# A change to a kernel

A Trainium2 kernel in raw Bass for eight cores. Each change is traced through the code before it is run; then its result is given, and at the end why.

## The inputs

From the reference program:

~~~python
D_MODEL = 1024
BATCH = 8
SEQ = 2048
DEPTH = 1
HEAD_DIM = 64
N_Q_HEADS = 8
N_KV_HEADS = 2
GROUP = N_Q_HEADS // N_KV_HEADS
WINDOW = 128
BLOCK = 128
ATTN_WIDTH = N_Q_HEADS * HEAD_DIM
KV_WIDTH = N_KV_HEADS * HEAD_DIM
CONV_CHANNELS = 512
CONV_GROUPS = 8
CONV_WIDTH = 31
N_BRANCHES = 2
Q_OFF = 0
K_OFF = Q_OFF + ATTN_WIDTH
V_OFF = K_OFF + KV_WIDTH
GLU_OFF = V_OFF + KV_WIDTH
GATE_OFF = GLU_OFF + 2 * CONV_CHANNELS
IN_WIDTH = GATE_OFF + N_BRANCHES * D_MODEL
D_FF = int(math.ceil(8 * D_MODEL / 3 / 256)) * 256
EPS = 1e-5
NEG = -1e30
kernel_name = "hybrid_swa_sink_conformer_conv_gated"
def setup_inputs(seed: int = 0) -> dict:
    key = jax.random.key(seed)
    ks = jax.random.split(key, 20)
    L, D, C = DEPTH, D_MODEL, CONV_CHANNELS
    nrm = lambda k, shape, fan_in: jax.random.normal(k, shape, jnp.float32) * fan_in ** -0.5
    gain = lambda k, shape: 1.0 + 0.01 * jax.random.normal(k, shape, jnp.float32)
    small = lambda k, shape: 0.01 * jax.random.normal(k, shape, jnp.float32)
    return {
        "x": jax.random.normal(ks[0], (BATCH, SEQ, D), jnp.float32),
        "g_mix_norm": gain(ks[1], (L, D)),
        "w_in": nrm(ks[2], (L, D, IN_WIDTH), D),
        "b_in": small(ks[3], (L, IN_WIDTH)),
        "sinks": 0.5 * jax.random.normal(ks[4], (L, N_Q_HEADS), jnp.float32),
        "conv_w": nrm(ks[5], (L, CONV_WIDTH, C), CONV_WIDTH),
        "conv_b": small(ks[6], (L, C)),
        "ln_g": gain(ks[7], (L, C)),
        "ln_b": small(ks[8], (L, C)),
        "w_attn_proj": nrm(ks[9], (L, ATTN_WIDTH, D), ATTN_WIDTH),
        "w_conv_proj": nrm(ks[10], (L, C, D), C),
        "b_conv_proj": small(ks[11], (L, D)),
        "w_out": nrm(ks[12], (L, D, D), D),
        "g_ffn_norm": gain(ks[13], (L, D)),
        "w_ffn_in": nrm(ks[14], (L, D, 2 * D_FF), D),
        "w_ffn_down": nrm(ks[15], (L, D_FF, D), D_FF),
        "g_final": gain(ks[16], (D,)),
    }
~~~

## The kernel

This version passes the check below. Parts that the changes do not touch are left out, as marked.

~~~python
from contextlib import ExitStack
import numpy as np
import concourse.bass as bass
import concourse.mybir as mybir
from concourse.bass_utils import run_bass_kernel_spmd
F32 = mybir.dt.float32
BF16 = mybir.dt.bfloat16
I32 = mybir.dt.int32
AF = mybir.ActivationFunctionType
ALU = mybir.AluOpType
NCORES = 8
D = 1024
T = 2048
NTT = 16
NTG = 4
HD = 64
NQH = 8
ATTN_W = 512
CC = 512
CW = 31
Q_OFF = 0
K_OFF = 512
V_OFF = 640
GLU_OFF = 768
GATE_OFF = 1792
IN_W = 3840
DFF = 2816
NFF = 22
EPS = 1e-5
SCALE = HD ** -0.5
FF_GROUPS = [5, 5, 6, 6]
NRING = 14
MORD = [(c, g) for c in range(3) for g in range(2)] + [(c, 2) for c in range(3)] + [(3, g) for g in range(3)] \
    + [(c, 3) for c in range(4)] + [(c, g) for c in range(4, 8) for g in range(4)]
FORD = [(f, g) for f in range(2) for g in range(3)] + [(f, 3) for f in range(2)] \
    + [(f, g) for f in range(2, NFF) for g in range(4)]
NORMS = {n: 8 + n for n in range(8)}
NMW = 24
NRW = NMW + 2 * NFF
class Arena:
    def __init__(self, t, nbytes):
        self.t = t
        self.nbytes = nbytes
        self.off = 0
    def region(self, nbytes):
        o = self.off
        self.off += (nbytes + 31) // 32 * 32
        assert self.off <= self.nbytes, self.off
        return o
    def f32(self, off, n):
        assert off % 4 == 0 and off + 4 * n <= self.nbytes, (off, n)
        return self.t[:, off // 4: off // 4 + n]
    def bf16(self, off, n):
        assert off % 4 == 0 and n % 2 == 0 and off + 2 * n <= self.nbytes, (off, n)
        return self.t[:, off // 4: off // 4 + n // 2].bitcast(BF16)
    def i32(self, off, n):
        return self.t[:, off // 4: off // 4 + n].bitcast(I32)
def build_program():
    nc = bass.Bass("TRN2", target_bir_lowering=False)
    stack = ExitStack()
    def din(name, shape):
        return nc.dram_tensor(name, list(shape), F32, kind="ExternalInput").ap()
# ... lines 63 to 79 left out
    out_d = nc.dram_tensor("out", [T, D], F32, kind="ExternalOutput").ap()
    z_d = nc.dram_tensor("z_scratch", [4, 128, 32 + T], BF16, kind="Internal").ap()
    ARENA_BYTES = 211968
    arena_t = stack.enter_context(nc.sbuf_tensor("arena", [128, ARENA_BYTES // 4], F32))
    A = Arena(arena_t, ARENA_BYTES)
    GBC = A.region(4096)
    IDENT = A.region(256)
    IDF = A.region(64 * 4)
    ONES = A.region(256)
    NROW = 50
    CST = A.region(64 * 4)
    BVBC = A.region(128 * 4)
    SINK = A.region(8 * 4)
    SSO = A.region(48 * 4)
    RSTDO = A.region(48 * 4)
    EPSB = A.region(32)
    EM = A.region(64)
    MH = A.region(32)
    WCOL = A.region(16 * 8 * 4)
    DEN = A.region(16 * 4)
    JUNK = A.region(32)
    HT = A.region(32768)
    AC = A.region(32768)
    WAB = A.region(28672)
    XR = A.region(16384)
    XN = A.region(8192)
    QKVZ = A.region(4096 + 4096 + 4160 + 4352)
    QT1 = A.region(4096)
    ZS = A.region(17408)
    WS = A.region(8192)
    PT = A.region(8192 + 3072)
    TN = A.region(4096)
    LNR = A.region(8192 + 4096 + 4096 + 4096 + 4096)
# ... lines 113 to 127 left out
    hT = A.bf16(HT, 8 * T).rearrange("p (c t) -> p c t", c=8)
    attnT = A.bf16(AC, 4 * T).rearrange("p (c t) -> p c t", c=4)
    convT = A.bf16(AC + 16384, 4 * T).rearrange("p (c t) -> p c t", c=4)
    wqkv = A.bf16(WAB, 8 * 768).rearrange("p (k m) -> p k m", k=8)
# ... lines 132 to 138 left out
    ZPAD = 32
    zT = A.bf16(QKVZ + 12352, 2 * 512).rearrange("p (c t) -> p c t", c=2)
    zpad = A.bf16(QKVZ + 12352 + 2048, 4 * 32).rearrange("p (c t) -> p c t", c=4)
    ZSW = 544
# ... lines 143 to 163 left out
    def mT(c):
        return (mTa if c < 4 else mTb)[:, c % 4, :]
# ... lines 166 to 168 left out
    x2 = [A.f32(o, 1024) for o in x2_off]
    xn_f = A.bf16(HT, 1024)
    lo_f = A.f32(HT + 4096, 512)
    actT = A.bf16(XR, 6 * T).rearrange("p (f t) -> p f t", f=6)
    wd_sb = [A.bf16(o, 6 * 1024).rearrange("p (f n) -> p f n", f=6) for o in (ZS, LNR)]
    sgt = A.f32(LNR + 12288, 2 * 512).rearrange("p (b t) -> p b t", b=2)
    ps_t = stack.enter_context(nc.psum_tensor("ps", [128, 8 * 512], F32))
    ps = [ps_t[:, 512 * i:512 * (i + 1)] for i in range(8)]
# ... lines 177 to 179 left out
    R_CB, R_LG, R_LB, R_BCP = 30, 34, 38, 42
    B_K, B_GA, B_GB, B_G0, B_G1 = 4, 6, 10, 14, 22
    def col(i):
        return cst[:, i:i + 1]
    def sem(name):
        return stack.enter_context(nc.semaphore(name))
# ... lines 186 to 197 left out
    p_gbc, p_cst, p_wc, p_hT = sem("p_gbc"), sem("p_cst"), sem("p_wc"), sem("p_hT")
    p_q, p_k, p_v, p_s, p_pv, p_aT = (sem("p_" + n) for n in ("q", "k", "v", "s", "pv", "aT"))
    p_gb, p_ga, p_c, p_lm, p_lq = (sem("p_" + n) for n in ("gb", "ga", "c", "lm", "lq"))
    p_g0, p_ya, p_g1, p_yc = (sem("p_" + n) for n in ("g0", "ya", "g1", "yc"))
    p_o, p_h2, p_fg, p_fu, p_fd = (sem("p_" + n) for n in ("o", "h2", "fg", "fu", "fd"))
    a_sq, a_rt, a_hT, a_sink, a_exp, a_aT = (sem("a_" + n) for n in ("sq", "rt", "hT", "sink", "exp", "aT"))
    a_tanh, a_cid, a_csq, a_ln, a_rs, a_th = (sem("a_" + n) for n in ("tanh", "cid", "csq", "ln", "rs", "th"))
    a_g0, a_g1, a_sq2, a_h2, a_si = (sem("a_" + n) for n in ("g0", "g1", "sq2", "h2", "si"))
    a_fsq, a_frt, a_fhi = (sem("a_" + n) for n in ("fsq", "frt", "fhi"))
    v_gbc, v_w32, v_em, v_cst, v_wc, v_ap, v_hT = (sem("v_" + n) for n in ("gbc", "w32", "em", "cst", "wc", "ap", "hT"))
    v_q, v_k, v_v, v_dn, v_pn, v_tn1, v_z = (sem("v_" + n) for n in ("q", "k", "v", "dn", "pn", "tn1", "z"))
    v_ybf, v_mn, v_stB, v_stA, v_aff, v_cv = (sem("v_" + n) for n in ("ybf", "mn", "stB", "stA", "aff", "cv"))
    v_e2, v_e3, v_m, v_o, v_ap2 = (sem("v_" + n) for n in ("e2", "e3", "m", "o", "ap2"))
    v_act, v_d, v_frc, v_flo = (sem("v_" + n) for n in ("act", "d", "frc", "flo"))
    g_c, g_w32z, g_vone, g_zpad, g_diag = (sem("g_" + n) for n in ("c", "w32z", "vone", "zpad", "diag"))
    g_rs, g_sel, g_ln, g_g1, g_rs2, g_fhi = (sem("g_" + n) for n in ("rs", "sel", "ln", "g1", "rs2", "fhi"))
    C_SS, C_EPS, C_MH, C_ONESF, C_IOTA, C_ID, C_IDF, C_ONES = range(1, 9)
    def si(n, w):
        return 0 if n == 0 else 2 * n - (1 if w == 1 else 0)
    midx = {u: i for i, u in enumerate(MORD)}
    fidx = {u: i for i, u in enumerate(FORD)}
    ring_at = []
    count = [0] * NRING
    for i in range(NRW):
        count[i % NRING] += 32 if i < NMW and i % 3 == 0 else 16
        ring_at.append(count[i % NRING])
    def f_first(gi):
        return sum(FF_GROUPS[:gi])
    bank_of = {}
    freed = [None] * 8
    turn = [0, 4, 4]
    block = stack.enter_context(nc.Block())
    @block.tensor
    def _(pe):
        def claim(b, sem_, value):
            if freed[b] is not None:
                pe.wait_ge(*freed[b])
            freed[b] = (sem_, value)
        def bank(name, sem_, value):
            b = turn[1] + turn[0] % turn[2]
            turn[0] += 1
            claim(b, sem_, value)
            bank_of[name] = b
            return ps[b]
        def h_wait(tg):
            pe.wait_ge(v_hT, 4 * tg + 4)
            pe.wait_ge(a_hT, 4 * tg + 4)
        def proj(out, lhs, tg):
            for k in range(8):
                ins = pe.matmul(out=out, lhsT=lhs(k), rhs=hT[:, k, tg * 512:(tg + 1) * 512], start=k == 0, stop=k == 7)
            return ins
        def q_mm(out, k, h, tg):
            for g in range(2):
                ins = pe.matmul(out=out[64 * g:64 * g + 64, :], lhsT=wqkv[:, k, 256 * g + 64 * h:256 * g + 64 * h + 64],
                                rhs=hT[:, k, tg * 512:(tg + 1) * 512], start=k == 0, stop=k == 7,
                                tile_position=(0, 64 * g))
            return ins
        def hT_tile(tt):
            pe.wait_ge(v_ap, tt + 1)
            for hh in range(2):
                if tt < 4:
                    claim(2 * tt + hh, v_hT if hh == 0 else a_hT, tt + 1)
                    bank_of["hT", tt, hh] = 2 * tt + hh
                else:
                    bank(("hT", tt, hh), v_hT if hh == 0 else a_hT, tt + 1)
                o = ps_bf[bank_of["hT", tt, hh]]
                for c in range(4):
                    ins = pe.transpose(out=o[:, c * 128:(c + 1) * 128],
                                       in_=xn[:, tt % 4, (4 * hh + c) * 128:(4 * hh + c + 1) * 128], identity=ident)
                ins.then_inc(p_hT, 1)
        def k_unit(tg):
            o = bank(("k", tg), v_k, tg + 1)
            proj(o, lambda k: wqkv[:, k, 512:640], tg).then_inc(p_k, 1)
        def v_unit(tg):
            o = bank(("v", tg), v_v, tg + 1)
            for j in range(4):
                tt = 4 * tg + j
                for k in range(8):
                    ins = pe.matmul(out=o[:, j * 128:(j + 1) * 128], lhsT=hT[:, k, tt * 128:(tt + 1) * 128],
                                    rhs=wqkv[:, k, 640:768], start=k == 0, stop=k == 7)
            ins.then_inc(p_v, 1)
        def q_unit(tg, h):
            o = bank(("q", tg, h), v_q, 4 * tg + h + 1)
            for k in range(8):
                ins = q_mm(o, k, h, tg)
            ins.then_inc(p_q, 1)
        def scores(n, w):
            tg, kb = n // 4, n - 1 + w
            i = si(n, w)
            if w == 1 and n % 4 == 0:
                pe.wait_ge(v_q, 4 * tg + 4)
                pe.wait_ge(v_k, tg + 1)
            claim(0, a_exp, i + 1)
            claim(1, a_exp, i + 1)
# ... lines 292 to 313 left out
        def aT_block(n):
            pe.wait_ge(v_pn, n + 1)
            bank(("aT", n), a_aT, n + 1)
            o = ps_bf[bank_of["aT", n]]
            for c in range(4):
                ins = pe.transpose(out=o[:, c * 128:(c + 1) * 128], in_=attn_tm[:, n % 3, c * 128:(c + 1) * 128],
                                   identity=ident)
            ins.then_inc(p_aT, 1)
        def glu_b(t, u):
            o = bank(("gb", t, u), a_tanh, 4 * t + u + 1)
            for k in range(8):
                if t == 0 and u == 0 and k % 2 == 0:
                    pe.wait_ge(d_glu[k // 2], 32)
                ins = pe.matmul(out=o, lhsT=wglu[:, k, 512 + 128 * u:640 + 128 * u], rhs=hT[:, k, t * 512:(t + 1) * 512],
                                start=k == 0, stop=k == 7)
            ins.then_inc(p_gb, 1)
        def glu_a(t, u):
            o = bank(("ga", t, u), v_z, 4 * t + u + 1)
            proj(o, lambda k: wglu[:, k, 128 * u:128 * u + 128], t).then_inc(p_ga, 1)
        def conv(t, c):
            pe.wait_ge(d_fill[c], 64 * (t + 1))
            pe.wait_ge(g_diag, 4 * c + 4)
            o = bank(("c", t, c), a_csq, 4 * t + c + 1)
            for m in range(8):
                for cg in range(4):
                    ins = pe.matmul(out=o[32 * cg:32 * (cg + 1), :], lhsT=wS[:, 4 * c + cg, m, :],
                                    rhs=zs[c][:, cg, 4 * m:4 * m + 512], start=m == 0, stop=m == 7,
                                    tile_position=(0, 32 * cg))
            ins.then_inc(p_c, 1)
        def ln_sums(t):
            pe.wait_ge(g_c, C_ONES)
            pe.wait_ge(v_ybf, 4 * t + 4)
            o = bank(("lm", t), v_mn, 2 * t + 1)
            for c in range(4):
                ins = pe.matmul(out=o, lhsT=ones_bf, rhs=ybf[:, c, :], start=c == 0, stop=c == 3)
            ins.then_inc(p_lm, 1)
            pe.wait_ge(a_csq, 4 * t + 4)
            o = bank(("lq", t), v_stB, t + 1)
            for c in range(4):
                ins = pe.matmul(out=o, lhsT=ones_bf, rhs=ysq[:, c, :], start=c == 0, stop=c == 3)
            ins.then_inc(p_lq, 1)
        pe.wait_ge(g_c, C_ONESF)
        pe.wait_ge(d_grow, 16)
        for hh in range(2):
            claim(hh, v_gbc, hh + 1)
            pe.matmul(out=ps[hh], lhsT=onesf, rhs=grow[:, 512 * hh:512 * (hh + 1)], start=True, stop=True).then_inc(p_gbc, 1)
        pe.wait_ge(g_c, C_ID)
        for tt in range(4):
            hT_tile(tt)
        pe.wait_ge(g_c, C_IDF)
        pe.wait_ge(d_brow, 16 * 7)
        claim(3, v_cst, 1)
        pe.transpose(out=ps[3][:, 0:NROW], in_=brow, identity=identf[0:NROW, 0:NROW]).then_inc(p_cst, 1)
        h_wait(0)
        for h in range(4):
            claim(h, v_q, 4)
            bank_of["q", 0, h] = h
        o_k = bank(("k", 0), v_k, 1)
        for k in range(8):
            pe.wait_ge(d_qkv[k], 16)
            for h in range(4):
                ins = q_mm(ps[h], k, h, 0)
                if k == 7:
                    ins.then_inc(p_q, 1)
            ins = pe.matmul(out=o_k, lhsT=wqkv[:, k, 512:640], rhs=hT[:, k, 0:512], start=k == 0, stop=k == 7)
        ins.then_inc(p_k, 1)
        v_unit(0)
        pe.wait_ge(v_w32, 1)
        claim(2, v_wc, 1)
        selv = ident[0:32, 0:32].rearrange("p (m q) -> p m q", q=4)
        for G in range(16):
            for jj in range(4):
                ins = pe.matmul(out=ps[2][32 * jj:32 * (jj + 1), 8 * G:8 * (G + 1)],
                                lhsT=w32b[:, 32 * G:32 * (G + 1)], rhs=selv[:, :, jj],
                                start=True, stop=True, tile_position=(0, 32 * jj))
        ins.then_inc(p_wc, 1)
        scores(0, 1)
        hT_tile(4)
        hT_tile(5)
        scores(1, 1)
        hT_tile(6)
        hT_tile(7)
        pv(0)
        scores(1, 0)
        h_wait(1)
        k_unit(1)
        q_unit(1, 0)
        aT_block(0)
# ... lines 402 to 483 left out
        def h2_tile(tt):
            pe.wait_ge(v_ap2, tt + 1)
            bank(("h2", tt), a_h2, tt + 1)
            o = ps_bf[bank_of["h2", tt]]
            for c in range(8):
                ins = pe.transpose(out=o[:, c * 128:(c + 1) * 128], in_=xn[:, tt % 4, c * 128:(c + 1) * 128],
                                   identity=ident)
            ins.then_inc(p_h2, 1)
        for tt in range(NTT):
            if tt % 4 == 0:
                pe.wait_ge(v_m, midx[7, tt // 4] + 1)
            for fh in range(2):
                if tt == 0:
                    pe.wait_ge(d_wo[fh], 16)
                o = bank(("o", tt, fh), v_o, 2 * tt + fh + 1)
                for k in range(8):
                    ins = pe.matmul(out=o, lhsT=mT(k)[:, tt * 128:(tt + 1) * 128],
                                    rhs=w_out_sb[:, k, fh * 512:(fh + 1) * 512], start=k == 0, stop=k == 7)
                ins.then_inc(p_o, 1)
            if tt >= 2:
                h2_tile(tt - 2)
        for gi, nf in enumerate(FF_GROUPS):
            f0 = f_first(gi)
            for j in range(4 * f0, 4 * (f0 + nf)):
                f, tg = FORD[j]
                ig, iu = NMW + 2 * f, NMW + 2 * f + 1
                rg, ru = ig % NRING, iu % NRING
                if j == 4:
                    h2_tile(14)
                    h2_tile(15)
                if f == 0:
                    pe.wait_ge(a_h2, 4 * tg + 4)
                if tg == 0:
                    pe.wait_ge(d_ring[rg], ring_at[ig])
                o = bank(("fg", j), a_si, j + 1)
                proj(o, lambda k: ring[rg][:, k, :], tg).then_inc(p_fg, 1)
                if tg == 0:
                    pe.wait_ge(d_ring[ru], ring_at[iu])
                o = bank(("fu", j), v_act, j + 1)
                proj(o, lambda k: ring[ru][:, k, :], tg).then_inc(p_fu, 1)
            pe.wait_ge(d_wd[gi % 2], 16 * (gi // 2 + 1))
            for tt in range(NTT):
                if tt % 4 == 0:
                    pe.wait_ge(v_act, fidx[f0 + nf - 1, tt // 4] + 1)
                for fh in range(2):
                    j = 32 * gi + 2 * tt + fh
                    o = bank(("d", j), v_d, j + 1)
                    for fi in range(nf):
                        ins = pe.matmul(out=o, lhsT=actT[:, fi, tt * 128:(tt + 1) * 128],
                                        rhs=wd_sb[gi % 2][:, fi, fh * 512:(fh + 1) * 512], start=fi == 0, stop=fi == nf - 1)
                    ins.then_inc(p_fd, 1)
    @block.scalar
    def _(act):
        def square(tt):
            j = tt % 4
            act.wait_ge(d_x[j], 16 * (tt // 4 + 1))
            if tt >= 4:
                act.wait_ge(p_hT, 2 * (tt - 4) + 2)
            act.activation(out=xn[:, j, :], in_=xst[:, j, :], func=AF.Square, scale=1.0 / 32.0,
                           accum_out=ss[:, tt:tt + 1]).then_inc(a_sq, 1)
        def square_root(tt):
            square(tt)
            act.wait_ge(a_sq, tt + 1)
            act.activation(out=rstd[:, tt:tt + 1], in_=ss[:, tt:tt + 1], func=AF.Ln, bias=epsb).then_inc(a_rt, 1)
            act.wait_ge(a_rt, 2 * tt + 1)
            act.activation(out=rstd[:, tt:tt + 1], in_=rstd[:, tt:tt + 1], func=AF.Exp, scale=-0.5).then_inc(a_rt, 1)
        def hT_copy(tt):
            act.wait_ge(p_hT, 2 * tt + 2)
            act.activation(out=hT[:, 4:8, tt * 128:(tt + 1) * 128],
                           in_=ps_bf[bank_of["hT", tt, 1]][:, 0:512].rearrange("p (c j) -> p c j", c=4),
                           func=AF.Copy).then_inc(a_hT, 1)
        def aT_copy(n):
            act.wait_ge(p_aT, n + 1)
            act.activation(out=attnT[:, :, n * 128:(n + 1) * 128],
                           in_=ps_bf[bank_of["aT", n]][:, 0:512].rearrange("p (c j) -> p c j", c=4),
                           func=AF.Copy).then_inc(a_aT, 1)
        def exp(n, w):
            i = si(n, w)
            act.wait_ge(p_s, i + 1)
            if n >= 2:
                act.wait_ge(p_pv, n - 1)
            act.activation(out=ptb[:, n % 2, w, :, :].rearrange("p g q -> p (g q)"), in_=ps_t[:, 0:1024], func=AF.Exp,
                           scale=SCALE).then_inc(a_exp, 1)
        def glu_tanh(t, u):
            i = 4 * t + u
            act.wait_ge(p_gb, i + 1)
            if i >= 2:
                act.wait_ge(v_z, i - 1)
            act.activation(out=tnh[:, u % 2, :], in_=ps[bank_of["gb", t, u]], func=AF.Tanh, scale=0.5,
                           bias=col(B_GB + u)).then_inc(a_tanh, 1)
        def conv_out(t, c):
            i = 4 * t + c
            act.wait_ge(p_c, i + 1)
            if t >= 2:
                act.wait_ge(v_cv, i - 7)
            if t == 1 and c == 0:
                act.wait_ge(p_hT, 32)
            act.activation(out=y32[t % 2][:, c, :], in_=ps[bank_of["c", t, c]], func=AF.Identity,
                           bias=col(R_CB + c)).then_inc(a_cid, 1)
            if t >= 1:
                act.wait_ge(p_lq, t)
            act.activation(out=ysq[:, c, :], in_=ps[bank_of["c", t, c]], func=AF.Square,
                           bias=col(R_CB + c)).then_inc(a_csq, 1)
        def ln_root(t):
            act.wait_ge(v_stB, t + 1)
            act.activation(out=stB, in_=stB, func=AF.Ln).then_inc(a_ln, 1)
            act.wait_ge(a_ln, t + 1)
            act.activation(out=stB, in_=stB, func=AF.Exp, scale=-0.5).then_inc(a_rs, 1)
        def ln_tanh(t, c):
            i = 4 * t + c
            act.wait_ge(v_aff, i + 1)
            if i >= 2:
                act.wait_ge(v_cv, i - 1)
            act.activation(out=th[:, c % 2, :], in_=y32[t % 2][:, c, :], func=AF.Tanh).then_inc(a_th, 1)
        act.dma_start(out=grow, in_=g_mix_d).then_inc(d_grow, 16)
        act.dma_start(out=w32[1:32, :], in_=conv_w_d).then_inc(d_cw, 16)
        act.wait_ge(g_c, C_EPS)
        act.activation(out=junk, in_=epsb, func=AF.Ln)
        for tt in range(4):
            square_root(tt)
        for tt in range(4):
            hT_copy(tt)
        act.wait_ge(d_sink, 16)
        act.activation(out=expsink, in_=expsink, func=AF.Exp).then_inc(a_sink, 1)
        act.wait_ge(v_cst, 3)
        square_root(4)
        square_root(5)
        for h in (2, 3):
            act.wait_ge(p_q, h + 1)
            act.activation(out=qT[0][:, h, :], in_=ps[bank_of["q", 0, h]], func=AF.Identity, bias=col(h)).then_inc(v_q, 1)
        square_root(6)
        exp(0, 1)
        hT_copy(4)
        square_root(7)
        hT_copy(5)
        exp(1, 1)
        hT_copy(6)
        hT_copy(7)
        exp(1, 0)
        aT_copy(0)
        exp(2, 1)
        exp(2, 0)
        aT_copy(1)
        exp(3, 1)
        for t in range(NTG):
            for u in range(4):
                n = 4 * t + u
                if t >= 1:
                    exp(n, 1)
                if n == 1 or n >= 5:
                    aT_copy(2 if n == 1 else n - 2)
                if t >= 1 and u == 3:
                    conv_out(t - 1, 1)
                if t >= 2 and u == 0:
                    conv_out(t - 2, 3)
                glu_tanh(t, u)
                if n == 0:
                    exp(3, 0)
                if t >= 1:
                    exp(n, 0)
                if t == 0:
                    square(NORMS[n])
                if n - 1 in NORMS:
                    hT_copy(NORMS[n - 1])
                if t == 1:
                    square(NORMS[n])
                if t >= 1:
                    if t >= 3 and u == 0:
                        ln_tanh(t - 3, 0)
                        ln_tanh(t - 3, 1)
                    if t >= 2 and u == 1:
                        ln_root(t - 2)
                    if u >= 2:
                        conv_out(t - 1, 2 * u - 4)
                    if t >= 3 and u >= 2:
                        ln_tanh(t - 3, u)
        def gates(i):
            c, tg = MORD[i]
            eb = i % 2
            act.wait_ge(p_g0, i + 1)
            if i == 1:
                act.wait_ge(p_pv, 16)
            if i >= 2:
                act.wait_ge(v_e2, i - 1)
            act.activation(out=etmp[:, eb, 0, :], in_=ps[bank_of["g0", i]], func=AF.Tanh, scale=0.5,
                           bias=col(B_G0 + c)).then_inc(a_g0, 1)
            act.wait_ge(p_g1, i + 1)
            if i >= 2:
                act.wait_ge(v_e3, i - 1)
            act.activation(out=etmp[:, eb, 1, :], in_=ps[bank_of["g1", i]], func=AF.Tanh, scale=0.5,
                           bias=col(B_G1 + c)).then_inc(a_g1, 1)
        aT_copy(14)
        conv_out(2, 3)
        for i in range(32):
            gates(i)
            if i == 0:
                for c in range(4):
                    ln_tanh(1, c)
            if i == 1:
                aT_copy(15)
                ln_root(2)
            if i in (2, 3):
                ln_tanh(2, 2 * i - 4)
                conv_out(3, 2 * i - 4)
                ln_tanh(2, 2 * i - 3)
                conv_out(3, 2 * i - 3)
            if i == 5:
                ln_root(3)
            if i in (7, 8):
                ln_tanh(3, 2 * i - 14)
                ln_tanh(3, 2 * i - 13)
        def h2_copy(tt):
            act.wait_ge(p_h2, tt + 1)
            act.activation(out=hT[:, :, tt * 128:(tt + 1) * 128],
                           in_=ps_bf[bank_of["h2", tt]].rearrange("p (c j) -> p c j", c=8),
                           func=AF.Copy).then_inc(a_h2, 1)
        for tt in range(NTT):
            act.wait_ge(v_o, 2 * tt + 2)
            if tt >= 4:
                act.wait_ge(p_h2, tt - 3)
            act.activation(out=xn[:, tt % 4, :], in_=x2[tt], func=AF.Square, scale=1.0 / 32.0,
                           accum_out=ss[:, 16 + tt:17 + tt]).then_inc(a_sq2, 1)
            if tt >= 2:
                h2_copy(tt - 2)
        for j in range(4 * NFF):
            act.wait_ge(p_fg, j + 1)
            if j >= 2:
                act.wait_ge(v_act, j - 1)
            if j == 0:
                act.wait_ge(p_o, 32)
            act.activation(out=sgt[:, j % 2, :], in_=ps[bank_of["fg", j]], func=AF.Silu).then_inc(a_si, 1)
            if j == 3:
                h2_copy(14)
                h2_copy(15)
        act.wait_ge(p_fu, 4 * NFF)
        for tt in range(NTT):
            c = 32 + tt
            act.wait_ge(v_d, 96 + 2 * tt + 2)
            if tt >= 1:
                act.wait_ge(a_fsq, tt)
            act.activation(out=xn_f, in_=x2[tt], func=AF.Square, scale=1.0 / 32.0,
                           accum_out=ss[:, c:c + 1]).then_inc(a_fsq, 1)
            act.wait_ge(a_fsq, tt + 1)
            act.activation(out=rstd[:, c:c + 1], in_=ss[:, c:c + 1], func=AF.Sqrt, bias=epsb).then_inc(a_frt, 1)
            if tt < 14:
                act.wait_ge(v_frc, tt + 1)
                act.activation(out=x2[tt][:, 512:1024], in_=x2[tt][:, 512:1024], func=AF.Copy,
                               scale=rstd[:, c:c + 1]).then_inc(a_fhi, 1)
        act.wait_ge(v_frc, 16)
        act.wait_ge(g_fhi, 15)
        act.activation(out=lo_f, in_=lo_f, func=AF.Copy, scale=rstd[:, 47:48]).then_inc(a_fhi, 1)
        act.wait_ge(a_fhi, 15)
        act.dma_start(out=ov[:, 15, 0:512], in_=lo_f).then_inc(d_out, 16)
    @block.vector
    def _(dve):
        def apply(tt):
            if tt < 8:
                dve.wait_ge(a_rt, 2 * tt + 2)
            else:
                dve.wait_ge(g_rs, 2 * tt - 14)
            dve.scalar_tensor_tensor(out=xn[:, tt % 4, :], in0=xst[:, tt % 4, :], scalar=rstd[:, tt:tt + 1], in1=gbc,
                                     op0=ALU.mult, op1=ALU.mult).then_inc(v_ap, 1)
        def hT_copy(tt):
            dve.wait_ge(p_hT, 2 * tt + 1)
            dve.tensor_copy(out=hT[:, 0:4, tt * 128:(tt + 1) * 128],
                            in_=ps_bf[bank_of["hT", tt, 0]][:, 0:512].rearrange("p (c j) -> p c j", c=4)).then_inc(v_hT, 1)
        def q_out(tg, h):
            dve.wait_ge(p_q, 4 * tg + h + 1)
            if tg >= 2 and h == 0:
                dve.wait_ge(p_s, si(4 * (tg - 2) + 3, 0) + 1)
            dve.tensor_scalar(out=qT[tg % 2][:, h, :], in0=ps[bank_of["q", tg, h]], scalar1=col(h), scalar2=None,
                              op0=ALU.add).then_inc(v_q, 1)
        def k_out(tg):
            dve.wait_ge(p_k, tg + 1)
            dve.tensor_scalar(out=kT[:, tg * 512:(tg + 1) * 512], in0=ps[bank_of["k", tg]], scalar1=col(B_K), scalar2=None,
                              op0=ALU.add).then_inc(v_k, 1)
        def v_out(tg):
            dve.wait_ge(p_v, tg + 1)
            dve.tensor_tensor(out=v_aug[:, 4 * tg:4 * tg + 4, :, 0:64],
                              in0=ps[bank_of["v", tg]].rearrange("p (n g d) -> p n g d", n=4, g=2),
                              in1=bv_bc.rearrange("p (g d) -> p g d", g=2).unsqueeze(1).broadcast_to([128, 4, 2, 64]),
                              op=ALU.add).then_inc(v_v, 1)
        def pv_out(n):
            b = n % 2
# ... lines 768 to 771 left out
            dve.tensor_tensor(out=dn, in0=pso[:, :, :, 64], in1=expsink.rearrange("p (g h) -> p g h", g=2),
                              op=ALU.add).then_inc(v_dn, 1)
            dve.wait_ge(v_dn, 2 * n + 1)
            dve.reciprocal(out=den[:, b, :], in_=den[:, b, :]).then_inc(v_dn, 1)
# ... lines 776 to 780 left out
        def glu_t1(t, u):
            dve.wait_ge(a_tanh, 4 * t + u + 1)
            dve.tensor_scalar(out=tnh[:, u % 2, :], in0=tnh[:, u % 2, :], scalar1=1.0, scalar2=None,
                              op0=ALU.add).then_inc(v_tn1, 1)
        def glu_z(t, u):
            i = 4 * t + u
            dve.wait_ge(p_ga, i + 1)
            dve.wait_ge(v_tn1, i + 1)
            if i >= 2:
                dve.wait_ge(d_zst, 16 * (i - 1))
            dve.scalar_tensor_tensor(out=zT[:, u % 2, :], in0=ps[bank_of["ga", t, u]], scalar=col(B_GA + u),
                                     in1=tnh[:, u % 2, :], op0=ALU.add, op1=ALU.mult).then_inc(v_z, 1)
        def ybf_out(t, c):
            dve.wait_ge(a_cid, 4 * t + c + 1)
            if t >= 1:
                dve.wait_ge(p_lm, t)
            dve.tensor_copy(out=ybf[:, c, :], in_=y32[t % 2][:, c, :]).then_inc(v_ybf, 1)
        def ln_var(t):
            dve.wait_ge(p_lm, t + 1)
            dve.tensor_copy(out=stM, in_=ps[bank_of["lm", t]]).then_inc(v_mn, 1)
            if t >= 1:
                dve.wait_ge(g_ln, 8 * t)
            dve.wait_ge(v_mn, 2 * t + 1)
            dve.tensor_tensor(out=stA, in0=stM, in1=stM, op=ALU.mult).then_inc(v_mn, 1)
            dve.wait_ge(p_lq, t + 1)
            dve.wait_ge(v_mn, 2 * t + 2)
            dve.scalar_tensor_tensor(out=stB, in0=ps[bank_of["lq", t]], scalar=EPS, in1=stA, op0=ALU.add,
                                     op1=ALU.subtract).then_inc(v_stB, 1)
        def ln_mean(t):
            dve.wait_ge(a_rs, t + 1)
            dve.tensor_tensor(out=stA, in0=stM, in1=stB, op=ALU.mult).then_inc(v_stA, 1)
        def ln_affine(t, c):
            dve.wait_ge(g_ln, 8 * t + 2 * c + 2)
            dve.tensor_scalar(out=y32[t % 2][:, c, :], in0=y32[t % 2][:, c, :], scalar1=col(R_LG + c), scalar2=col(R_LB + c),
                              op0=ALU.mult, op1=ALU.add).then_inc(v_aff, 1)
        def ln_silu(t, c):
            dve.wait_ge(a_th, 4 * t + c + 1)
            dve.scalar_tensor_tensor(out=convT[:, c, t * 512:(t + 1) * 512], in0=th[:, c % 2, :], scalar=1.0,
                                     in1=y32[t % 2][:, c, :], op0=ALU.add, op1=ALU.mult).then_inc(v_cv, 1)
        for hh in range(2):
            dve.wait_ge(p_gbc, hh + 1)
            dve.tensor_copy(out=gbc[:, 512 * hh:512 * (hh + 1)], in_=ps[hh]).then_inc(v_gbc, 1)
        dve.wait_ge(g_c, C_ID)
        dve.tensor_tensor(out=emask, in0=ident[:, 0:32], in1=ident[:, 32:64], op=ALU.add).then_inc(v_em, 1)
        dve.wait_ge(v_em, 1)
        dve.tensor_tensor(out=emask, in0=emask, in1=ident[:, 64:96], op=ALU.add).then_inc(v_em, 1)
        dve.wait_ge(v_em, 2)
        dve.tensor_tensor(out=emask, in0=emask, in1=ident[:, 96:128], op=ALU.add).then_inc(v_em, 1)
        dve.wait_ge(v_gbc, 2)
        apply(0)
# ... lines 831 to 872 left out
        for t in range(NTG):
            for u in range(4):
# ... lines 875 to 884 left out
                    pv_out(n - 1)
                glu_t1(t, u)
                if 1 <= t < 3 and u == 3:
                    q_out(t + 1, 3)
                if t >= 1 and u == 3:
                    ybf_out(t - 1, 0)
                    ybf_out(t - 1, 1)
                glu_z(t, u)
                if n - 1 in NORMS:
                    hT_copy(NORMS[n - 1])
                if t >= 1:
                    if t >= 2 and u == 0:
                        ln_var(t - 2)
                    if u == 1 and t < 3:
                        k_out(t + 1)
                        q_out(t + 1, 0)
                        q_out(t + 1, 1)
                    if t >= 2 and u == 1:
                        ln_mean(t - 2)
                    if u == 2 and t < 3:
                        v_out(t + 1)
                    if t >= 2 and u == 3:
                        ln_affine(t - 2, 0)
                        ln_affine(t - 2, 1)
                    if t >= 3 and u == 0:
                        ln_affine(t - 3, 2)
                        ln_affine(t - 3, 3)
                    if t >= 3 and u == 1:
                        ln_silu(t - 3, 0)
                        ln_silu(t - 3, 1)
                    if t >= 3 and u >= 2:
                        ln_silu(t - 3, u)
                if n in NORMS:
                    apply(NORMS[n])
        def merge_a(i):
            eb = i % 2
            dve.wait_ge(p_ya, i + 1)
            dve.wait_ge(a_g0, i + 1)
            if i == 1:
                dve.wait_ge(d_zst, 256)
            if i >= 2:
                dve.wait_ge(v_m, i - 1)
            dve.scalar_tensor_tensor(out=etmp[:, eb, 2, :], in0=etmp[:, eb, 0, :], scalar=1.0, in1=ps[bank_of["ya", i]],
                                     op0=ALU.add, op1=ALU.mult).then_inc(v_e2, 1)
        def merge_c(i):
            c, tg = MORD[i]
            eb = i % 2
            dve.wait_ge(p_yc, i + 1)
            dve.wait_ge(g_g1, i + 1)
            if i >= 2:
                dve.wait_ge(v_m, i - 1)
            dve.scalar_tensor_tensor(out=etmp[:, eb, 3, :], in0=ps[bank_of["yc", i]], scalar=col(R_BCP + c),
                                     in1=etmp[:, eb, 1, :], op0=ALU.add, op1=ALU.mult).then_inc(v_e3, 1)
            dve.wait_ge(v_e3, i + 1)
            if c == 4 and tg == 0:
                dve.wait_ge(v_cv, 16)
                dve.wait_ge(p_lq, 4)
            dve.tensor_tensor(out=mT(c)[:, tg * 512:(tg + 1) * 512], in0=etmp[:, eb, 2, :], in1=etmp[:, eb, 3, :],
                              op=ALU.add).then_inc(v_m, 1)
        ybf_out(2, 2)
        ybf_out(2, 3)
# ... lines 946 to 948 left out
        for i in range(32):
            merge_a(i)
            if i == 0:
                for c in range(4):
                    ln_silu(1, c)
                ln_var(2)
            if i == 1:
# ... lines 956 to 960 left out
            if i in (2, 3):
                ybf_out(3, 2 * i - 4)
                ybf_out(3, 2 * i - 3)
                ln_silu(2, 2 * i - 4)
                ln_silu(2, 2 * i - 3)
            if i == 4:
                ln_var(3)
# ... lines 968 to 972 left out
            if i in (8, 9):
                ln_silu(3, 2 * i - 16)
                ln_silu(3, 2 * i - 15)
        def apply2(tt):
            dve.wait_ge(g_rs2, 2 * tt + 2)
            if tt == 0:
                dve.wait_ge(d_gbc, 16)
            dve.scalar_tensor_tensor(out=xn[:, tt % 4, :], in0=x2[tt], scalar=rstd[:, 16 + tt:17 + tt], in1=gbc,
                                     op0=ALU.mult, op1=ALU.mult).then_inc(v_ap2, 1)
        for tt in range(NTT):
            dve.wait_ge(d_x2[tt], 16)
            for fh in range(2):
                xs_ = x2[tt][:, fh * 512:(fh + 1) * 512]
                dve.wait_ge(p_o, 2 * tt + fh + 1)
                dve.scalar_tensor_tensor(out=xs_, in0=ps[bank_of["o", tt, fh]], scalar=0.5, in1=xs_, op0=ALU.mult,
                                         op1=ALU.add).then_inc(v_o, 1)
            if tt >= 1:
                apply2(tt - 1)
        apply2(15)
        for gi, nf in enumerate(FF_GROUPS):
            f0 = f_first(gi)
            for j in range(4 * f0, 4 * (f0 + nf)):
                f, tg = FORD[j]
                dve.wait_ge(a_si, j + 1)
                dve.wait_ge(p_fu, j + 1)
                if gi == 0 and f == 4 and tg == 0:
                    dve.wait_ge(p_h2, 16)
                if gi >= 1 and f == f0 and tg == 0:
                    dve.wait_ge(p_fd, 32 * gi)
                dve.tensor_tensor(out=actT[:, f - f0, tg * 512:(tg + 1) * 512], in0=sgt[:, j % 2, :],
                                  in1=ps[bank_of["fu", j]], op=ALU.mult).then_inc(v_act, 1)
            for tt in range(NTT):
                for fh in range(2):
                    j = 32 * gi + 2 * tt + fh
                    xs_ = x2[tt][:, fh * 512:(fh + 1) * 512]
                    dve.wait_ge(p_fd, j + 1)
                    if gi == 0:
                        dve.wait_ge(v_ap2, tt + 1)
                    else:
                        dve.wait_ge(v_d, j - 31)
                    dve.tensor_tensor(out=xs_, in0=xs_, in1=ps[bank_of["d", j]], op=ALU.add).then_inc(v_d, 1)
                if gi == 3:
                    for f_tt in ([tt - 1] if 1 <= tt < 15 else [14, 15] if tt == 15 else []):
                        c = 32 + f_tt
                        dve.wait_ge(a_frt, f_tt + 1)
                        dve.reciprocal(out=rstd[:, c:c + 1], in_=rstd[:, c:c + 1]).then_inc(v_frc, 1)
                        dve.wait_ge(v_frc, f_tt + 1)
                        if f_tt == 0:
                            dve.wait_ge(d_gbc, 32)
                        for h in {14: (0, 1), 15: (1,)}.get(f_tt, (0,)):
                            part = x2[f_tt][:, 512 * h:512 * h + 512]
                            dve.scalar_tensor_tensor(out=part, in0=part, scalar=rstd[:, c:c + 1],
                                                     in1=gbc[:, 512 * h:512 * h + 512], op0=ALU.mult,
                                                     op1=ALU.mult).then_inc(v_flo, 1)
    @block.gpsimd
    def _(pool):
        def rms_root(tt):
            pool.wait_ge(a_sq, tt + 1)
            pool.tensor_scalar(out=rstd[:, tt:tt + 1], in0=ss[:, tt:tt + 1], scalar1=EPS, scalar2=None,
                               op0=ALU.add).then_inc(g_rs, 1)
            pool.wait_ge(g_rs, 2 * tt - 15)
            pool.tensor_tensor(out=rstd[:, tt:tt + 1], in0=rstd[:, tt:tt + 1], in1=mhalf[:, 0:1],
                               op=ALU.pow).then_inc(g_rs, 1)
        def select(n, w):
            i = si(n, w)
            pool.wait_ge(a_exp, i + 1)
            sl = ptb[:, n % 2, w, :, :].rearrange("p g (h q) -> p g h q", h=4)
            if w == 1:
                pool.affine_select(out=sl, in_=sl, pattern=[[0, 2], [0, 4], [1, 128]], base=0, channel_multiplier=-1,
                                   compare_op=ALU.is_ge, fill=0.0).then_inc(g_sel, 1)
            else:
                pool.affine_select(out=sl, in_=sl, pattern=[[0, 2], [0, 4], [-1, 128]], base=-1, channel_multiplier=1,
                                   compare_op=ALU.is_ge, fill=0.0).then_inc(g_sel, 1)
        def ln_norm(t, c):
            if c == 0:
                pool.wait_ge(v_stA, t + 1)
            pool.tensor_tensor(out=y32[t % 2][:, c, :], in0=y32[t % 2][:, c, :], in1=stB, op=ALU.mult).then_inc(g_ln, 1)
            pool.wait_ge(g_ln, 8 * t + 2 * c + 1)
            pool.tensor_tensor(out=y32[t % 2][:, c, :], in0=y32[t % 2][:, c, :], in1=stA, op=ALU.subtract).then_inc(g_ln, 1)
# ... lines 1052 to 1082 left out
        def qkv_load(k):
            pool.dma_start(out=wqkv[:, k, :], in_=w_in_d[128 * k:128 * (k + 1), 0:768]).then_inc(d_qkv[k], 16)
        pool.memset(ones_bf, 1.0 / CC).then_inc(g_c, 1)
        pool.memset(v_aug[:, :, :, 64:65], 1.0).then_inc(g_vone, 1)
# ... lines 1087 to 1127 left out
        for i in range(32):
            c, tg = MORD[i]
            pool.wait_ge(a_g1, i + 1)
            pool.tensor_scalar(out=etmp[:, i % 2, 1, :], in0=etmp[:, i % 2, 1, :], scalar1=1.0, scalar2=1.0,
                               op0=ALU.add, op1=ALU.mult).then_inc(g_g1, 1)
            if i == 4:
                pool.wait_ge(p_c, 16)
# ... lines 1135 to 1150 left out
        for tt in range(NTT):
            c = 16 + tt
            pool.wait_ge(a_sq2, tt + 1)
            pool.tensor_scalar(out=rstd[:, c:c + 1], in0=ss[:, c:c + 1], scalar1=EPS, scalar2=None,
                               op0=ALU.add).then_inc(g_rs2, 1)
            pool.wait_ge(g_rs2, 2 * tt + 1)
            pool.tensor_tensor(out=rstd[:, c:c + 1], in0=rstd[:, c:c + 1], in1=mhalf[:, 0:1],
                               op=ALU.pow).then_inc(g_rs2, 1)
        def wd_load(gi):
            f0, nf = f_first(gi), FF_GROUPS[gi]
            if gi < 2:
                pool.wait_ge(p_o, 32)
            else:
                pool.wait_ge(p_fd, 32 * (gi - 1))
            pool.dma_start(out=wd_sb[gi % 2][:, 0:nf, :],
                           in_=w_fd_d[f0 * 128:(f0 + nf) * 128, :].rearrange("(f p) n -> p f n", p=128)).then_inc(d_wd[gi % 2], 16)
        wd_load(0)
        for f in range(NFF):
# ... lines 1169 to 1173 left out
        for tt in range(14):
# ... lines 1175 to 1178 left out
            pool.tensor_tensor(out=hi, in0=hi, in1=gbc[:, 512:1024], op=ALU.mult).then_inc(g_fhi, 1)
        pool.wait_ge(v_d, 127)
        pool.tensor_tensor(out=lo_f, in0=x2[15][:, 0:512], in1=gbc[:, 0:512], op=ALU.mult).then_inc(g_fhi, 1)
    @block.sync
    def _(sp):
        def x_load(tt):
            j = tt % 4
            if tt >= 4:
                sp.wait_ge(v_ap, tt - 3)
            sp.dma_start(out=xst[:, j, :], in_=xv[:, tt, :]).then_inc(d_x[j], 16)
        for tt in range(4):
# ... lines 1190 to 1204 left out
        for tt in range(5, 8):
            x_load(tt)
        sp.wait_ge(d_glu[2], 32)
        for tt in range(8, 12):
# ... lines 1209 to 1230 left out
        for tt in range(5):
            sp.dma_start(out=x2[tt], in_=xv[:, tt, :]).then_inc(d_x2[tt], 16)
        sp.wait_ge(v_cv, 16)
        for tt in range(5, 7):
            sp.dma_start(out=x2[tt], in_=xv[:, tt, :]).then_inc(d_x2[tt], 16)
        sp.wait_ge(p_yc, 32)
        for tt in range(7, 15):
            sp.dma_start(out=x2[tt], in_=xv[:, tt, :]).then_inc(d_x2[tt], 16)
        sp.wait_ge(v_m, 32)
        sp.dma_start(out=x2[15], in_=xv[:, 15, :]).then_inc(d_x2[15], 16)
        sp.wait_ge(v_ap2, 16)
        sp.dma_start(out=gbc, in_=g_fin_d.broadcast_to([128, D])).then_inc(d_gbc, 16)
        for tt in range(14):
            sp.wait_ge(v_flo, tt + 1)
            sp.wait_ge(g_fhi, tt + 1)
            sp.dma_start(out=ov[:, tt, :], in_=x2[tt]).then_inc(d_out, 16)
        sp.wait_ge(v_flo, 16)
        sp.dma_start(out=ov[:, 14, :], in_=x2[14]).then_inc(d_out, 16)
        sp.wait_ge(v_flo, 17)
        sp.dma_start(out=ov[:, 15, 512:1024], in_=x2[15][:, 512:1024]).then_inc(d_out, 16)
        sp.wait_ge(d_out, 16 * 17)
    stack.close()
    return nc
_NC_CACHE = {}
def _get_nc():
    if "nc" not in _NC_CACHE:
        _NC_CACHE["nc"] = build_program()
    return _NC_CACHE["nc"]
# ... lines 1259 to 1285 left out
def kernel(**inputs):
    inputs = {k: np.asarray(v) for k, v in inputs.items()}
    nc = _get_nc()
    in_maps = make_in_maps(inputs)
    res = run_bass_kernel_spmd(nc, in_maps, core_ids=list(range(NCORES)))
    out = np.stack([np.asarray(r["out"]).reshape(T, D) for r in res.results], axis=0)
    return out.astype(np.float32)
~~~

## The check

Each version is built for the chip and then run in the instruction-level simulator with its race detector on. The run must end, and the outputs must be finite and agree with the reference within bounds. A version can fail by a data race, a semaphore race, a deadlock, NaN or inf, wrong values, a read of memory that it has not written, or a refusal by the build. The simulator fills memory that was never written with NaN and refuses most reads of bytes that still belong to an earlier tile.

## Change 1, to the kernel above

~~~diff
--- before.py
+++ after.py
@@ -223,6 +223,8 @@
         ring_at.append(count[i % NRING])
     def f_first(gi):
         return sum(FF_GROUPS[:gi])
+    def parts(j):
+        return ((0, 256), (256, 256)) if j == 127 else ((0, 512),)
     bank_of = {}
     freed = [None] * 8
     turn = [0, 4, 4]
@@ -368,15 +370,13 @@
         for h in range(4):
             claim(h, v_q, 4)
             bank_of["q", 0, h] = h
-        o_k = bank(("k", 0), v_k, 1)
         for k in range(8):
             pe.wait_ge(d_qkv[k], 16)
             for h in range(4):
                 ins = q_mm(ps[h], k, h, 0)
                 if k == 7:
                     ins.then_inc(p_q, 1)
-            ins = pe.matmul(out=o_k, lhsT=wqkv[:, k, 512:640], rhs=hT[:, k, 0:512], start=k == 0, stop=k == 7)
-        ins.then_inc(p_k, 1)
+        k_unit(0)
         v_unit(0)
         pe.wait_ge(v_w32, 1)
         claim(2, v_wc, 1)
@@ -527,11 +527,13 @@
                     pe.wait_ge(v_act, fidx[f0 + nf - 1, tt // 4] + 1)
                 for fh in range(2):
                     j = 32 * gi + 2 * tt + fh
-                    o = bank(("d", j), v_d, j + 1)
-                    for fi in range(nf):
-                        ins = pe.matmul(out=o, lhsT=actT[:, fi, tt * 128:(tt + 1) * 128],
-                                        rhs=wd_sb[gi % 2][:, fi, fh * 512:(fh + 1) * 512], start=fi == 0, stop=fi == nf - 1)
-                    ins.then_inc(p_fd, 1)
+                    for part, (lo, w) in enumerate(parts(j)):
+                        o = bank(("d", j, part), v_d, j + part + 1)
+                        for fi in range(nf):
+                            ins = pe.matmul(out=o[:, 0:w], lhsT=actT[:, fi, tt * 128:(tt + 1) * 128],
+                                            rhs=wd_sb[gi % 2][:, fi, fh * 512 + lo:fh * 512 + lo + w],
+                                            start=fi == 0, stop=fi == nf - 1)
+                        ins.then_inc(p_fd, 1)
     @block.scalar
     def _(act):
         def square(tt):
@@ -613,8 +615,8 @@
             act.activation(out=qT[0][:, h, :], in_=ps[bank_of["q", 0, h]], func=AF.Identity, bias=col(h)).then_inc(v_q, 1)
         square_root(6)
         exp(0, 1)
+        square_root(7)
         hT_copy(4)
-        square_root(7)
         hT_copy(5)
         exp(1, 1)
         hT_copy(6)
@@ -653,10 +655,10 @@
                         ln_tanh(t - 3, 1)
                     if t >= 2 and u == 1:
                         ln_root(t - 2)
+                    if t >= 3 and u >= 2:
+                        ln_tanh(t - 3, u)
                     if u >= 2:
                         conv_out(t - 1, 2 * u - 4)
-                    if t >= 3 and u >= 2:
-                        ln_tanh(t - 3, u)
         def gates(i):
             c, tg = MORD[i]
             eb = i % 2
@@ -718,7 +720,7 @@
         act.wait_ge(p_fu, 4 * NFF)
         for tt in range(NTT):
             c = 32 + tt
-            act.wait_ge(v_d, 96 + 2 * tt + 2)
+            act.wait_ge(v_d, 96 + 2 * tt + 2 + (tt == 15))
             if tt >= 1:
                 act.wait_ge(a_fsq, tt)
             act.activation(out=xn_f, in_=x2[tt], func=AF.Square, scale=1.0 / 32.0,
@@ -903,6 +905,8 @@
                         ln_mean(t - 2)
                     if u == 2 and t < 3:
                         v_out(t + 1)
+                    if t >= 3 and u >= 2:
+                        ln_silu(t - 3, u)
                     if t >= 2 and u == 3:
                         ln_affine(t - 2, 0)
                         ln_affine(t - 2, 1)
@@ -912,8 +916,6 @@
                     if t >= 3 and u == 1:
                         ln_silu(t - 3, 0)
                         ln_silu(t - 3, 1)
-                    if t >= 3 and u >= 2:
-                        ln_silu(t - 3, u)
                 if n in NORMS:
                     apply(NORMS[n])
         def merge_a(i):
@@ -1004,13 +1006,15 @@
             for tt in range(NTT):
                 for fh in range(2):
                     j = 32 * gi + 2 * tt + fh
-                    xs_ = x2[tt][:, fh * 512:(fh + 1) * 512]
-                    dve.wait_ge(p_fd, j + 1)
                     if gi == 0:
                         dve.wait_ge(v_ap2, tt + 1)
                     else:
                         dve.wait_ge(v_d, j - 31)
-                    dve.tensor_tensor(out=xs_, in0=xs_, in1=ps[bank_of["d", j]], op=ALU.add).then_inc(v_d, 1)
+                    for part, (lo, w) in enumerate(parts(j)):
+                        xs_ = x2[tt][:, fh * 512 + lo:fh * 512 + lo + w]
+                        dve.wait_ge(p_fd, j + part + 1)
+                        dve.tensor_tensor(out=xs_, in0=xs_, in1=ps[bank_of["d", j, part]][:, 0:w],
+                                          op=ALU.add).then_inc(v_d, 1)
                 if gi == 3:
                     for f_tt in ([tt - 1] if 1 <= tt < 15 else [14, 15] if tt == 15 else []):
                         c = 32 + f_tt
~~~

### Trace

**Step 1. Hunks in order.**
- `parts(j)`: new helper; one (0, 512) piece, or two 256-wide pieces for j = 127.
- PE, start: the key matmuls of group 0 leave the interleaved loop and become `k_unit(0)`; bank key ("k", 0), semaphore `p_k`.
- PE, down projection: key ("d", j, part), claims on `v_d`, increments on `p_fd`.
- ACT: `square_root(7)` moves ahead of `hT_copy(4)`; `xn`, `ss`, `rstd`, `a_sq`, `a_rt`, `a_hT`.
- ACT, t = 3, u = 2 and 3: `ln_tanh(0, u)` moves ahead of `conv_out(2, 2u-4)`; `th`, `y32[0]`, `ysq`.
- ACT, final norm: the wait on `v_d` rises by one for tt = 15.
- DVE: `ln_silu(0, u)` moves ahead of the affines of u = 3; `th`, `y32`, `convT`.
- DVE, down projection: the residual add runs per piece; the WAR/RAW wait comes before `p_fd`.

**Step 2. `k_unit(0)`.** Does it take another bank? The first four `hT_tile` calls use `claim` directly, so `turn[0]` is still 0 when the key bank is taken; before and after, ("k", 0) gets bank 4 and `v_unit(0)` bank 5. The claim on bank 4 waits for `v_hT >= 3`, already covered by `h_wait(0)`. The weights: the loop has waited on all eight `d_qkv[k]` by then. `proj` reads `hT[:, k, 0:512]`, the same operand, with start at k = 0 and stop at k = 7, and `.then_inc(p_k, 1)` still gives p_k = 1. The four q groups still increment `p_q` at k = 7, giving 1 to 4 in order; they no longer have a key matmul between them. Nothing in the q loop waits for `v_k`. Closed.

**Step 3. `square_root(7)` early.** Its waits: `d_x[3] >= 32`, and `p_hT >= 2*3+2 = 8`, which means that the transposes of tile 3 have finished reading `xn[:, 3]`. Then `a_sq >= 8`, `a_rt >= 15`. The order of squares remains 4, 5, 6, 7, so these counts are unchanged.

Can it block `hT_copy(4)` in a cycle? Load 7 on SP follows load 6, which `square_root(6)` already needs, and adds only `v_ap >= 4`. `hT_copy(4)` needs p_hT = 10, hence `hT_tile(4)`, hence `v_ap >= 5`. So `v_ap >= 4` was always reached without `a_hT = 5`. The SP lines before the loop are partly left out, but load 6 lies behind them too. `apply(7)` waits `a_rt >= 16`, so it still follows the square that scribbles on the same `xn` slot. No cycle.

**Step 4. ACT order at t = 3.** With real numbers, u = 2: `ln_tanh(0, 2)` has i = 2 and waits `v_aff >= 3` and `v_cv >= 1`. `v_aff` reaches 4 when DVE runs `ln_affine(0, 2)` and `(0, 3)` at (3, 0); `v_cv` reaches 2 at (3, 1), fed by the tanhs that ACT issued at (3, 0). None of those DVE instructions needs `conv_out(2, 0)`; `ln_mean(1)` at (3, 1) needs `ln_root(1)`, issued by ACT at (3, 1). So delaying `conv_out(2, 0)` closes no loop.

u = 3: `conv_out(2, 1)` (v_cv >= 2) comes first, then `glu_tanh`, then `ln_tanh(0, 3)` with `v_aff >= 4` and `v_cv >= 2`, then `conv_out(2, 2)` with `v_cv >= 10-7 = 3`. The third count comes from `ln_silu(0, 2)` at DVE's (3, 2), which needs a_th = 3, given at ACT's (3, 2). `th[:, 0]` is rewritten only after v_cv = 1 and `th[:, 1]` after v_cv = 2, the two silus that read those slots. `y32[0][:, 2]` is overwritten by `conv_out(2, 2)` only after its silu. Ordered.

**Step 5. DVE order at t = 3.** At u = 2 no affine runs, so nothing is swapped. At u = 3 the order becomes `ybf_out(2, 0)`, `ybf_out(2, 1)`, `glu_z`, `ln_silu(0, 3)`, `ln_affine(1, 0)`, `ln_affine(1, 1)`. Does the silu wait for something behind an affine? It needs a_th = 4 from `ln_tanh(0, 3)`, whose v_aff = 4 was met at (3, 0). ACT work before that tanh includes `conv_out(2, 1)`, which the `ybf_out` pair needs too. `v_aff` still counts (0,0)…(0,3), (1,0), (1,1), and `v_cv` still counts in c order. The silu reads `y32[0]`, the affines write `y32[1]`: disjoint. The silu's read of the affine's result on the same engine is covered through `a_th`; the Trainium skill's "VectorE: DVE Perf Modes" says that its DRAIN does not make such a read safe. After the loop, `conv_out(2, 3)` needs v_cv = 4, given by this silu. Holds.

**Step 6. Down projection on PE.** First trip j = 0: `parts` gives one piece, `o[:, 0:512]`, claim (v_d, 1), p_fd = 1: as before. Middle j = 64: claim 65, p_fd = 65. Last j = 127: piece 0 claims (v_d, 128), writes 256 columns of weight slice 512 to 768, p_fd = 128; piece 1 takes the next bank, claims (v_d, 129), slice 768 to 1024, p_fd = 129. Does the second group's start clear the first group's bits? The PSUM page of the Trainium skill confines that clear to the output's own 2 KiB bank, and `bank` advances `turn[0]`, so the pieces lie in different banks. Each claim waits for the previous user of its own bank. No bank is claimed after this, so the rotation harms nobody.

**Step 7. Down projection on DVE.** At j = 127: wait `v_d >= 96`, meaning that the add of j = 95 on the same half of x2[15] has landed; this covers both pieces. Then `p_fd >= 128`, add on columns 512 to 767 from `bank_of["d", 127, 0]`, v_d = 128; `p_fd >= 129`, add on 768 to 1023, v_d = 129. The pieces tile the half without overlap, and each takes a single PSUM input. DVE can read one bank while PE writes the other. Moving the `v_ap2` or `v_d` wait before `p_fd` keeps both waits, and neither depends on that add.

**Step 8. Other readers of the longer counts.** `p_fd` is also waited at 32·gi or 32·(gi-1), at most 96, before the extra increment. Pool's `v_d >= 127` means j = 126, the low half of x2[15], which is all that it reads. ACT's tt = 14 waits 96+28+2 = 126, after j = 125; tt = 15 waits 96+30+2+1 = 129, so the square reads the whole row after both pieces. DVE's final scaling of x2[15] waits `a_frt >= 16`, behind that square. `part` is reassigned in the scaling loop, but `enumerate` binds it afresh at each use. `v_flo` still ends at 17. No printed reader uses the old ("d", j) key.

**Step 9. Weighing.** No step leaves a fault. The riskiest new access is ACT's read of x2[15] beside the split add; `act.wait_ge(v_d, 96 + 2 * tt + 2 + (tt == 15))` closes it at 129. The reordered tanh and silu form the only plausible deadlock, and their counts come from earlier trips or preceding issues. The forecast is that the version passes; the remaining doubt sits in the left-out lines.

Verdict before the run: it passes the check (chance of passing: 95 in 100).

### Result

The version passed the check. It also gave the right result on a Trainium2 chip.

## Why change 1 passed

A near version failed with a data race:

~~~text
PsumBankConflict: PSUM bank conflict (core 0): DVE READ(ps) and the earlier PE WRITE(ps) both use PSUM bank 3, partitions 0-31, and nothing orders them: the earlier instruction is PE instruction #5055 and engine DVE is only synchronized with PE instructions through #5049.
Prior Instruction I-6190 :  PE Matmult out=[dt.float32@ps_set+1792:[[4096, 128], [1, 256]]] in=[dt.bfloat16@arena_set+99552:[[105984, 128], [1, 256]], dt.bfloat16@arena_set+62656:[[105984, 128], [1, 128]]] start_tensor_calc=False stop_tensor_calc=True tile_size=(128, 128) tile_position=(0, 0)  update:S[p_fd]++1
[cut]
~~~

From that version to this one:

~~~diff
--- before.py
+++ after.py
@@ -528,8 +528,8 @@
                 for fh in range(2):
                     j = 32 * gi + 2 * tt + fh
-                    o = bank(("d", j), v_d, j + 1)
-                    for lo, w in parts(j):
+                    for part, (lo, w) in enumerate(parts(j)):
+                        o = bank(("d", j, part), v_d, j + part + 1)
                         for fi in range(nf):
-                            ins = pe.matmul(out=o[:, lo:lo + w], lhsT=actT[:, fi, tt * 128:(tt + 1) * 128],
+                            ins = pe.matmul(out=o[:, 0:w], lhsT=actT[:, fi, tt * 128:(tt + 1) * 128],
                                             rhs=wd_sb[gi % 2][:, fi, fh * 512 + lo:fh * 512 + lo + w],
                                             start=fi == 0, stop=fi == nf - 1)
@@ -1014,5 +1014,5 @@
                         xs_ = x2[tt][:, fh * 512 + lo:fh * 512 + lo + w]
                         dve.wait_ge(p_fd, j + part + 1)
-                        dve.tensor_tensor(out=xs_, in0=xs_, in1=ps[bank_of["d", j]][:, lo:lo + w],
+                        dve.tensor_tensor(out=xs_, in0=xs_, in1=ps[bank_of["d", j, part]][:, 0:w],
                                           op=ALU.add).then_inc(v_d, 1)
                 if gi == 3:
~~~

The riskiest place is the last down-projection unit, j = 127, which is now two matmul groups with two DVE adds. DVE starts on piece 0 at `dve.wait_ge(p_fd, j + part + 1)`, that is 128, while PE may already be writing piece 1. What keeps this right is `o = bank(("d", j, part), v_d, j + part + 1)` inside the piece loop: each call advances `turn[0]`, so the pieces lie in different PSUM banks, and DVE reads each through `bank_of["d", j, part]`.

The near version called `bank(("d", j), ...)` once and wrote `o[:, lo:lo + w]`. Its message names a PE write of 256 columns at `ps_set+1792`; 1792 = 3·512 + 256, the upper half of bank 3. DVE was synchronised only through an earlier PE instruction, #5049, and the write is #5055, six later: likely piece 0's last matmul and piece 1's sixth (`FF_GROUPS[3]` is 6). Disjoint columns did not help. The PSUM skill page gives the rule: two engines on one bank and quadrant at once collide, at any address; the message applies it.

The other end is kept by `act.wait_ge(v_d, 96 + 2 * tt + 2 + (tt == 15))`, 129 for the last tile, so the square reads the row after both adds.

The trace in hindsight. The forecast was right. Steps 6 and 7 decided it: two pieces, two banks, with `p_fd` 128 and 129 matched to `v_d` 128 and 129. Step 6 gave separate banks as protection against the accumulate-bit clear; step 7's "DVE can read one bank while PE writes the other" is the reason that the near version's failure confirms.

Step 4's counts hold on recount: the `v_cv >= 2` of `conv_out(2, 1)` is met by DVE's silus at (3, 1), and the `v_cv >= 3` of `conv_out(2, 2)` by the silu at DVE's (3, 2), whose a_th = 3 ACT gives at its (3, 2).

Step 3 rested partly on left-out SP lines; the run settles that doubt, and the reordered tanh and silu did not deadlock.

To carry over. When one matmul group is split so that another engine drains the first piece while TensorE writes the next, check that the pieces lie in different PSUM banks, not only in different columns, and that every wait on the lengthened counts whose access needs all the pieces reaches the last piece.
